# A change to a kernel

A Trainium2 kernel in raw Bass. Each change is traced through the code before it is run; then its result is given, and at the end why.

## The inputs

From the reference program:

~~~python
D_MODEL = 1024
BATCH = 1
SEQ = 512
DEPTH = 1
N_MEM = 256
CONV_CH = D_MODEL
CONV_WIDTH = 31
N_HEADS = 8
HEAD_DIM = D_MODEL // N_HEADS
ATTN_W = N_HEADS * HEAD_DIM
IDX_HEADS = 8
IDX_DIM = 64
TOPK_MAX = 256
Q_BLOCK = 128
X_HEADS = 4
X_HEAD_DIM = 128
X_W = X_HEADS * X_HEAD_DIM
D_FF = 4 * D_MODEL
EPS = 1e-6
IN_SIZES = (CONV_CH, CONV_CH, ATTN_W, ATTN_W, ATTN_W, IDX_HEADS * IDX_DIM, IDX_DIM, IDX_HEADS, D_MODEL, D_MODEL)
IN_WIDTH = sum(IN_SIZES)
ML_HEADS = 4
ML_QK = 64
ML_V = 128
ML_CONV = 4
ML_CHUNK = 64
MLA_HEADS = 8
MLA_NOPE = 64
MLA_ROPE = 32
MLA_V = 64
MLA_Q_RANK = 256
MLA_KV_RANK = 128
ROPE_THETA = 10000.0
D_FF_2 = 4 * D_MODEL
ML_WIDTH = ML_HEADS * ML_V
MLA_WIDTH = MLA_HEADS * MLA_V
MIX_WIDTH = ML_WIDTH + MLA_WIDTH
QK_COLS = 2 * ML_HEADS * ML_QK
GATE_COLS = 2 * ML_HEADS
IN_WIDTH_2 = QK_COLS + 2 * ML_WIDTH + GATE_COLS + MLA_Q_RANK + MLA_KV_RANK + MLA_ROPE
_drawn_inputs = setup_inputs
def setup_inputs(seed=0):
    out = dict(first_inputs(seed))
    for name, value in second_inputs(seed + 1).items():
        if name != "x":
            out[name + "_2"] = value
    return out
def setup_inputs(seed=0):
    import zlib
    import numpy as np
    out = dict(_drawn_inputs(seed))
    spreads = {}
    factors = {'norm_mix_g': 3.359,
     'b_gate': 8.0,
     'conv_ln_g': 5.128,
     'conv_ln_b': 5.342,
     'norm_x_g': 8.0,
     'norm_mem_g': 8.0,
     'conv_b_2': 15.195,
     'q_norm_2': 7.379,
     'kv_norm_2': 2.695,
     'norm_ffn_g': 4.187,
     'ml_head_norm_2': 7.511}
    for name, (base, spread) in spreads.items():
        noise = np.random.default_rng([zlib.crc32(name.encode()), seed]).standard_normal(out[name].shape)
        drawn = base * np.exp(spread * noise) if base else spread * noise
        out[name] = jnp.asarray(drawn.astype(out[name].dtype))
    for name, factor in factors.items():
        out[name] = (out[name] * factor).astype(out[name].dtype)
    return out
~~~

## The kernel

This version passes the check below. Parts that the changes do not touch are left out, as marked.

~~~python
from contextlib import ExitStack
import numpy as np
import concourse.bass as bass
from concourse import mybir
ALU = mybir.AluOpType
ACT = mybir.ActivationFunctionType
AX = mybir.AxisListType
F32 = mybir.dt.float32
F32R = mybir.dt.float32r
I32 = mybir.dt.int32
P = 128
D = 1024
KB = D // P
T = 512
TB = T // P
# ... lines 16 to 34 left out
RING = 4
AHEAD = 3
# ... lines 37 to 44 left out
CH = {}
_n = 0
for _name, _count in STAGES:
    CH[_name] = _n
# ... lines 49 to 53 left out
O = {}
_n = 0
for _name, _count in OUTS:
    O[_name] = _n
# ... lines 58 to 60 left out
WHOLE = 4
# ... lines 62 to 82 left out
NCONST = _n
EPS_COL, INV_COL, SIGN_COL, ONE_COL = 0, 1, 2, 3
# ... lines 85 to 95 left out
ml_floor ml_gated ml_hi ml_inv ml_mrow ml_ones ml_out ml_ready ml_root ml_s ml_sT ml_saved ml_scaled ml_sq
ml_turned ml_var norm2 o_gated o_hi o_ready o_scaled o_turned ox_first pT_copied pT_ready p_inv p_ready p_scaled
pad_zeroed post_added post_first post_scaled post_summed pv_done q_moved q_roped q_zeroed qi_split qk_pad
# ... lines 99 to 105 stand in the diff
BESIDE = [3, 3, 2, 4, 4, 4, 4, 3, 3, 2, 0, 2, 2, 2, 1, 1, 2, 1, 2, 1, 1, 1, 2, 1, 2, 1, 1, 1]
BESIDE_DONE = {2: 0, 4: 1, 6: 2, 9: 3, 15: 4, 21: 5, 27: 6}
BESIDE_BANK = 7
# ... lines 109 to 112 left out
KEYS_AT = {0: (1,), 4: (2, 3), 8: (4, 5), 10: (6, 7)}
GATES_AT = 1
EARLY_GATES = 13
# ... lines 116 to 122 stand in the diff
MEM_SUMS_AT = 4
def program(nc, stream, xT, memT, cols_in, consts_in, pos_in, out):
    with ExitStack() as ctx:
        def sem(name):
            return ctx.enter_context(nc.semaphore(name))
        def at(name, shape, offset, dt=F32):
            return nc.alloc_sbuf_tensor_at(name, shape, dt, offset=offset)
        W0, A0, B0, C0 = 2048, 34816, 67584, 101376
        G0, H0, QK0, BIAS0, KX0, TMP0, CON0 = 134144, 166912, 183296, 191488, 199680, 207872, 220160
# ... lines 132 to 148 left out
        rstd = at("rstd", [P, T], QK0)
        ssq = at("ssq", [P, T], QK0 + 2048)
        sq = at("sq", [P, 2, T], QK0 + 4096)
# ... lines 152 to 158 left out
        small0 = CON0 + 1792 + NCONST * 4
        top8 = at("top8", [P, 3, 8], small0)
        wiT = at("wiT", [P, TB, IDX_HEADS], small0 + 96)
# ... lines 162 to 167 stand in the diff
        rtcol = at("rtcol", [P, TB], small0 + 448)
        gcols = at("gcols", [P, 2, TB, ML_HEADS], small0 + 2528)
        fcols = at("fcols", [P, TB, ML_HEADS], small0 + 2656)
        mcol = at("mcol", [P, 4, TB], small0 + 2720)
        ncol = at("ncol", [P, TB], small0 + 2784)
        spread = at("spread", [P, TB, P], TMP0 + 8192)
        x_raw = at("x_raw", [P, KB, T], G0)
        xu_hi = at("xu_hi", [P, KB, T], C0, F32R)
        xu_lo = at("xu_lo", [P, KB, T], C0 + 16384, F32R)
        mem_raw = at("mem_raw", [P, KB, M], G0 + 16384)
        mem_sq = at("mem_sq", [P, KB, M], G0 + 24576)
# ... lines 179 to 232 left out
        mixed = at("mixed", [P, KB, T], C0)
# ... lines 234 to 241 left out
        ones = con("ones", P)
        eps = con("misc", 1, EPS_COL)
        ps = [ctx.enter_context(nc.psum_tensor(f"bank{i}", [P, 512], F32)) for i in range(8)]
        STAT = 4
        raw_landed = [sem(f"raw_landed{i}") for i in range(RING)]
        w_hi_done = sem("w_hi_done")
        w_lo_done = sem("w_lo_done")
# ... lines 249 to 257 left out
        sems = {n: sem(n) for n in SEMAPHORES.split()}
# ... lines 259 to 288 left out
        def _(sp):
# ... lines 290 to 302 left out
            for h in range(2):
                t = slice(h * HT, h * HT + HT)
                for i in range(KB):
                    if i in POOL_ADDS:
                        sp.wait_ge(sems["y_pool"], h * len(POOL_ADDS) + POOL_ADDS.index(i) + 1)
                    else:
                        sp.wait_ge(sems["y_written"], h * len(vector_adds) + vector_adds.index(i) + 1)
# ... lines 310 to 312 left out
        def _(pool):
            nc.gpsimd.memset(conv_in[:, :, 0:PAD], 0.0).then_inc(sems["pad_zeroed"], 1)
            def remainder(c, j):
                pool.wait_ge(w_hi_done, c + 1)
                nc.gpsimd.tensor_tensor(w_lo[:, j, :], w_raw[:, j, :], w_hi[:, j, :].bitcast(F32),
                                        ALU.subtract).then_inc(w_lo_done, 1)
# ... lines 319 to 325 left out
            pool.wait_ge(w_lo_done, CH["CQ"] // RING * RING)
# ... lines 327 to 331 left out
            pool.wait_ge(w_lo_done, CH["OA"])
# ... lines 333 to 336 left out
            def second_residual(unit, steps):
                pool.wait_ge(sems["rstd_ready"], 8)
                pool.wait_ge(sems["s_ready"], 4 * MLA_G + unit + 1)
                for i in steps:
                    j = i % KB
                    if i < KB:
                        gain = col("norm_final_g", j).to_broadcast([P, T])
                        nc.gpsimd.tensor_tensor(res[:, j, :], res[:, j, :], gain, ALU.mult).then_inc(sems["x2_gained"], 1)
                    else:
                        pool.wait_ge(sems["x2_gained"], j + 1)
                        nc.gpsimd.tensor_tensor(res[:, j, :], res[:, j, :], rstd[:, :], ALU.mult
                                                ).then_inc(sems["x2_done"], 1)
# ... lines 349 to 356 left out
            for c in range(CH["OM"], CH["WO"] + 1):
                remainder(c, c % RING)
# ... lines 359 to 361 left out
            remainder(CH["WO"] + 1, 1)
# ... lines 363 to 365 left out
            remainder(CH["WO"] + 2, 2)
            ml_lo(2)
            remainder(CH["WO"] + 3, 3)
            ml_lo(3)
# ... lines 370 to 383 stand in the diff
            for h in range(2):
                t = slice(h * HT, h * HT + HT)
                for j in POOL_ADDS:
                    pool.wait_ge(sems["y_scaled"], h * KB + j + 1)
                    nc.gpsimd.tensor_tensor(y_out[:, j, t], ffy[:, j, t], res[:, j, t], ALU.add
                                            ).then_inc(sems["y_pool"], 1)
        @block.tensor
        def _(pe):
            def mm(o, l, r, start=True, stop=True):
                return nc.tensor.matmul(o, l, r, start=start, stop=stop)
            def three(o, wh, wl, xh, xl, start, stop):
                mm(o, wh, xh, start, False)
# ... lines 396 to 402 left out
            def chunk(c, slot, o, bank, hi, lo, width=T, ready=None, base=0, first=None, ks=range(KB)):
                if ks[0] == 0:
                    pe.wait_ge(w_lo_done, c + 1)
# ... lines 406 to 414 left out
            def stage(name, n, hi, lo, width=T, ready=None, base=0):
                c0, o0 = CH[name], O[name]
                if n <= RING:
                    for j in range(n):
                        chunk(c0 + j, (c0 + j) % RING, o0 + j, (o0 + j) % RING, hi, lo, width,
                              ready if j == 0 else None, base)
                    return
                with pe.Fori(0, n // RING) as i:
                    for j in range(RING):
                        chunk(RING * i + c0 + j, (c0 + j) % RING, RING * i + (o0 + j), (o0 + j) % RING,
                              hi, lo, width, ready if j == 0 else None, base, first=o0 + j)
# ... lines 426 to 435 stand in the diff
                            k = 2 * t + kk
                            if ready is not None and b == 0:
                                pe.wait_ge(ready, base + k + 1)
                            o = ps[(o0 + b) % RING][:, :]
                            xh, xl = hi[:, k, b * P:(b + 1) * P], lo[:, k, b * P:(b + 1) * P]
                            wh, wl = w_slot(w_hi, slot, kk, T), w_slot(w_lo, slot, kk, T)
                            mm(o, xh, wh, k == 0, False)
                            mm(o, xh, wl, False, False)
                            m = mm(o, xl, wh, False, k == KB - 1)
                        if t == RING - 1 and b < blocks - 1:
                            m.then_inc(sems["rows_done"], 1)
                    m.then_inc(chunk_done, 1)
            def stat(n, bank, parts, width=T):
                for k, (s, v, part) in enumerate(parts):
                    if s is not None:
                        pe.wait_ge(s, v)
                    m = mm(ps[bank][:, 0:width], ones, part, k == 0, k == len(parts) - 1)
                m.then_inc(sems["stat_ready"], 1)
# ... lines 454 to 469 left out
            def attend(G0, n_heads, score, value, hook=None):
# ... lines 471 to 485 left out
                def values_out(n):
# ... lines 487 to 491 left out
                    for kb in range(nk):
                        m = mm(out_of(G)[0][:, qb * P:(qb + 1) * P], value(G, kb),
# ... lines 494 to 497 left out
                for n in range(n_units):
                    if n + 2 < n_units:
                        scores(n + 2)
                    if hook is not None:
                        hook(n)
                    turn(n)
                    if n >= 1:
# ... lines 505 to 512 stand in the diff
                return beside
            def first_values():
                pe.wait_ge(w_hi_done, 1)
                for kk in range(2):
                    w = slice(kk * T, (kk + 1) * T)
                    pe.wait_ge(sems["start_hi"], kk + 1)
                    for b in range(TB):
                        mm(ps[b][:, :], xu_hi[:, kk, b * P:(b + 1) * P], w_hi[:, 0, w], kk == 0, False)
                pe.wait_ge(w_lo_done, 1)
                for kk in range(2):
                    w = slice(kk * T, (kk + 1) * T)
                    for b in range(TB):
                        mm(ps[b][:, :], xu_hi[:, kk, b * P:(b + 1) * P], w_lo[:, 0, w], False, False)
                for kk in range(2):
                    w = slice(kk * T, (kk + 1) * T)
                    pe.wait_ge(sems["start_ready"], kk + 1)
                    for b in range(TB):
# ... lines 530 to 537 stand in the diff
                    for tb in range(TB):
                        m = nc.tensor.transpose(ps[5][:, tb * IDX_HEADS:(tb + 1) * IDX_HEADS],
                                                wi_rows[0:IDX_HEADS, tb * P:(tb + 1) * P],
                                                ident[0:IDX_HEADS, 0:IDX_HEADS])
                    m.then_inc(sems["wi_turned"], 1)
                    pe.wait_ge(sems["ki_split"], 4)
                elif j == 2:
# ... lines 545 to 554 left out
            def mem_keys(j, part):
                c, o = CH["MK"] + j, O["MK"] + j
                ks = (range(0, 3), range(3, 6), range(6, 8))[part]
                chunk(c, c % RING, o, o % RING, mem_hi, mem_lo, M, sems["start_ready"] if j == 0 else None, 2 * KB,
                      ks=ks)
            def mem_values(t, b):
                c, o = CH["MV"] + t, O["MV"] + b
                if b == 0:
                    pe.wait_ge(w_lo_done, c + 1)
# ... lines 564 to 576 left out
            for n in range(3 * IDX_HEADS):
# ... lines 578 to 584 left out
                mm(o, qi_parts[:, h, b], ki_lo[:, h % 2, keys], False, True).then_inc(sems["logits_ready"], 1)
# ... lines 586 to 603 left out
            def dsa_hook(n):
                filler, ks = (n - 2) // 2, range(4 * (n % 2), 4 * (n % 2) + 4)
# ... lines 606 to 613 left out
            def ln_total(n):
                pe.wait_ge(sems["ln_added"], (KB - 1) * n)
                mm(ps[STAT][:, :], ones, ln_rstd[:, :]).then_inc(sems["ln_sum"], 1)
# ... lines 617 to 625 left out
            def xq_chunk(h, ks=range(KB)):
# ... lines 627 to 629 left out
                chunk(CH["QX"] + h, (CH["QX"] + h) % RING, None, (3, 0, 1, 3)[h], b_hi, b_lo,
                      ready=sems["hg_ready"] if h == 0 else None, ks=ks)
# ... lines 632 to 636 left out
            stat(2, STAT, [(sems["ssq_added"], KB, ssq[:, :])])
# ... lines 638 to 645 left out
            for j in range(XH):
                c = CH["OX"] + j
                pe.wait_ge(w_lo_done, c + 1)
                for r in range(2):
# ... lines 650 to 654 left out
                        m = three(ps[o % RING][:, :], w_slot(w_hi, c % RING, r * XH + k),
                                  w_slot(w_lo, c % RING, r * XH + k), xo_hi[:, k, :], xo_lo[:, k, :],
                                  k == 0, k == XH - 1)
# ... lines 658 to 664 stand in the diff
                    chunk(g * 16 + (c0 + j), (c0 + j) % RING, g * 16 + (o0 + j), (o0 + j) % RING, hi, lo, T,
# ... lines 666 to 673 stand in the diff
                        ff_chunk(g, j, sems["f_ready"] if j == KB else None, g * KB + 32 * s)
# ... lines 675 to 684 stand in the diff
            stage("CKV", 1, a_hi, a_lo)
            stage("KR", 1, a_hi, a_lo)
            pe.wait_ge(sems["rt_done"], 1)
            for tb in range(TB):
                m = nc.tensor.transpose(ps[6][:, tb * P:(tb + 1) * P], ssq[:, tb * P:(tb + 1) * P], ident)
            m.then_inc(sems["rt_turned"], 1)
            for j in range(4):
# ... lines 692 to 694 left out
                else:
                    chunk(c, c % RING, o, o % RING, a_hi, a_lo, ks=range(4))
                    stat(6, STAT, [(sems["cq_squared"], k + 1, cq_sq[:, k, :]) for k in range(2)])
                    stat(7, 5, [(sems["cq_squared"], 3, cq_sq[:, 2, :])])
                    chunk(c, c % RING, o, o % RING, a_hi, a_lo, ks=range(4, KB))
            for t in range(2):
                c = CH["UQ"] + t
                pe.wait_ge(w_lo_done, c + 1)
                for j in range(4):
# ... lines 704 to 711 left out
                    if j < 3:
                        m.then_inc(sems["uq_out"], 1)
                m.then_inc(chunk_done, 1)
            c = CH["UKV"]
            pe.wait_ge(w_lo_done, c + 1)
# ... lines 717 to 739 left out
            def values_step(tb, k):
                c, o = CH["VM"] + k // 2, O["VM"] + tb
                if tb == 0 and k % 2 == 0:
                    pe.wait_ge(w_lo_done, c + 1)
# ... lines 744 to 753 left out
                elif k == KB - 1:
                    m.then_inc(sems["vm_rows"], 1)
# ... lines 756 to 760 left out
            def beside(n):
                for u in range(sum(BESIDE[:n]), sum(BESIDE[:n + 1])):
                    if u < TB * KB:
                        values_step(u // KB, u % KB)
                    else:
                        gate_step(u // KB - TB, u % KB)
# ... lines 767 to 864 left out
            def wo_step(j, i):
                c, o, k = CH["WO"] + j, O["WO"] + j, order[i]
                if i == 0:
                    pe.wait_ge(w_lo_done, c + 1)
# ... lines 869 to 886 left out
                    if u < 12:
                        wo_step(u // 6, u % 6)
            for j in range(KB):
# ... lines 890 to 899 stand in the diff
                if ks[0] == 0:
                    if a == 0:
                        pe.wait_ge(w_lo_done, c + 1)
                    bank_free(o)
                for k in ks:
                    m = three(ps[o % RING][:, a:b], w_slot(w_hi, c % RING, k), w_slot(w_lo, c % RING, k),
                              b_hi[:, k, a:b], b_lo[:, k, a:b], k == 0, k == KB - 1)
                if ks[-1] == KB - 1:
                    m.then_inc(chunk_done if a > 0 else sems["half_done"], 1)
            def end_sums(h):
                n = LAST_PART[h]
                pe.wait_ge(sems["part_ssq"], added(n))
                pe.wait_ge(sems["rstd_ready"], 10)
                for tb in range(2 * h, 2 * h + 2):
                    b = slice(tb * P, (tb + 1) * P)
                    mm(ps[(STAT, 6)[h]][:, tb:tb + 1], ssq[:, b], ones[:, 0:1], True, False)
                    if tb == 2 * h:
                        pe.wait_ge(sems["part_sq"], n + 1)
                    m = mm(ps[(STAT, 6)[h]][:, tb:tb + 1], sq[:, (KB - 1) % 2, b], ones[:, 0:1], False, True)
                m.then_inc(sems["half_sums"], 1)
# ... lines 920 to 937 left out
        def _(act):
# ... lines 939 to 945 left out
            def round_to(c):
                while rounded[0] <= min(c + AHEAD, CHUNKS - 1):
                    n = rounded[0]
                    round_chunk(n, n % RING, n // RING + 1)
                    rounded[0] += 1
            def root(n, dst, bank, scale, width=T, sums=None):
                if sums is None:
                    act.wait_ge(sems["stat_ready"], n + 1 if n < 9 else n)
                else:
                    act.wait_ge(*sums)
                A.activation(dst, ps[bank][:, 0:width], ACT.Sqrt, bias=eps, scale=scale).then_inc(sems["stat_root"], 1)
# ... lines 957 to 962 left out
            def attend(G0, n_heads, hook=None, after=None):
# ... lines 964 to 995 left out
                out_hi(G0 + n_heads - 1)
            act.dma_start(cols[:, :], cols_in).then_inc(cols_landed, 16)
            round_to(-AHEAD)
            act.wait_ge(cols_landed, 16)
            for i in range(RING):
                act.wait_ge(x_landed[i], 16)
                for k in (2 * i, 2 * i + 1):
                    A.activation(xu_hi[:, k, :], x_raw[:, k, :], ACT.Copy, scale=col("norm_mix_g", k)
                                 ).then_inc(sems["start_hi"], 1)
                if i < RING - 1:
                    round_to(i + 1 - AHEAD)
                for k in (2 * i, 2 * i + 1):
# ... lines 1008 to 1015 stand in the diff
                        act.wait_ge(sems["rows_done"], half * (TB - 1) + b + 1)
                    else:
                        act.wait_ge(chunk_done, CH["V"] + 4 * half + 4)
                    if half == 0 and b == 0:
                        act.wait_ge(sems["rstd_ready"], 1)
                    A.activation(values[:, b, half * T:(half + 1) * T], ps[(O["V"] + 4 * half + b) % RING][:, :], ACT.Copy,
# ... lines 1022 to 1092 left out
                A.copy(dst, ps[n % 2][:, :]).then_inc(evac_act, 1)
            def dsa_hook(n):
                if n >= 3 and n % 2 == 1:
# ... lines 1096 to 1101 stand in the diff
            round_to(CH["AO"])
            act.wait_ge(evac_act, DVE_FROM)
            for j in range(EARLY_GATES - KB, KB):
                A.activation(gate_a[:, j, :], gate_a[:, j, :], ACT.Sigmoid).then_inc(sems["gates_late"], 1)
            for k in range(KB):
                act.wait_ge(sems["centred"], k + 1)
                A.activation(ln_sq[:, k, :], conv_io[:, k, :], ACT.Square).then_inc(sems["ln_squared"], 1)
# ... lines 1109 to 1112 left out
            A.activation(ln_rstd[:, :], ps[STAT][:, :], ACT.Sqrt, bias=eps, scale=1.0 / D).then_inc(sems["ln_root"], 1)
# ... lines 1114 to 1132 left out
                A.copy(a_hi[:, j, :], gate_c[:, j, :]).then_inc(sems["mix_hi"], 1)
            def residual(e, hset, i, gain, dst_hi, done, src=None, gain_g=None):
                src = res if src is None else src
# ... lines 1136 to 1146 stand in the diff
                    A.activation(sq_g[:, :], src[:, i, :], ACT.Square, scale=gain_g).then_inc(sems["res_sqg"], 1)
            for j in range(KB):
                round_to(CH["MX"] + j)
                residual(0, 0, j, col("norm_x_g", j), b_hi, (evac_dve, O["MX"] + j + 1 - DVE_FROM))
            round_to(CH["QX"])
            root(2, rstd[:, :], STAT, 1.0 / D)
            round_to(CH["QX"] + 1)
            def x_hook(n):
                if n in (4, 8):
                    round_to(CH["QX"] + 2 + (n - 4) // 4)
            attend(X_G, XH, x_hook)
# ... lines 1158 to 1163 stand in the diff
                for j in range(upto):
                    if beside is not None:
                        beside(j)
                    n = g * 16 + (c0 + j)
                    if not isinstance(n, int):
                        m = c0 + j + AHEAD
# ... lines 1170 to 1172 left out
                    if j < KB:
# ... lines 1174 to 1178 left out
                        A.activation(ff_f[:, j % 2, :], ff_t[:, j % 2, :], ACT.Square).then_inc(sems["f_sq"], 1)
# ... lines 1180 to 1183 left out
            def feed_forward(name, s, last, beside=None, upto=2 * KB):
                ff_group(name, s, 0, beside=beside)
                with act.Fori(1, FF_GROUPS - 1) as g:
                    ff_group(name, s, g)
                rounded[0] = CH[name] + 16 * (FF_GROUPS - 1) + AHEAD
                ff_group(name, s, FF_GROUPS - 1, last, upto=upto)
# ... lines 1190 to 1205 left out
            A.activation(sq[:, 0, :], sq[:, 0, :], ACT.Sqrt, bias=eps).then_inc(sems["stat_root"], 1)
            round_to(CH["CKV"])
            for i in range(3):
                act.wait_ge(evac_dve, O["CQ"] + i + 1 - DVE_FROM)
                A.activation(cq_sq[:, i, :], cq[:, i, :], ACT.Square).then_inc(sems["cq_squared"], 1)
# ... lines 1211 to 1224 left out
            A.activation(gt[g4, 2, :], gt[g4, 2, :], ACT.Exp, scale=-1.0).then_inc(sems["gate_step"], 1)
# ... lines 1226 to 1234 left out
            def open_gate(j):
                act.wait_ge(evac_dve, (O["OA"] if j == 0 else O["OM"] + j - 1) + 1 - DVE_FROM)
                half = half_gain[:, j:j + 1]
# ... lines 1238 to 1241 left out
            for t in range(2):
                c, o = CH["UQ"] + t, O["UQ"] + 4 * t
                round_to(c)
                act.wait_ge(sems["uq_out"], 3 * t + 3)
# ... lines 1246 to 1293 left out
            def ml_hook(n):
# ... lines 1295 to 1297 left out
                if n == GATES_AT + 1:
                    act.wait_ge(sems["gcols_done"], 1)
                    A.activation(fcols[:, :, :], gcols[:, 1, :, :], ACT.Exp, scale=-1.0).then_inc(sems["floors_done"], 1)
# ... lines 1301 to 1304 left out
                for i, j in enumerate(SILU_AT.get(n, ())):
                    act.wait_ge(sems["ml_conv"], 2 * ML_TAPS * (1 + (n > 4)))
                    if j >= 2:
                        if j == 3:
                            act.wait_ge(sems["qk_silu"], 3)
                        A.activation(k_tanh[:, :], qk_ml[:, j, :], ACT.Tanh, scale=0.5).then_inc(sems["qk_tanh"], 1)
                        continue
                    act.wait_ge(sems["q_zeroed"], 2 * (j + 1))
                    for e in range(2):
                        r = slice(ML_QK * e, ML_QK * e + ML_QK)
                        A.activation(q_ml[2 * j + e][r, :], qk_ml[r, j, :], ACT.Tanh, scale=0.5
                                     ).then_inc(sems["qk_tanh"], 1)
# ... lines 1317 to 1350 left out
            for j in range(KB):
                round_to(CH["WO"] + j)
                if j < KB - 1:
                    residual(3, None, j, None, None, (evac_dve, O["WO"] + j + 1 - DVE_FROM), src=mixed)
                else:
                    act.wait_ge(chunk_done, CH["WO"] + j + 1)
# ... lines 1357 to 1372 stand in the diff
                c = slice(2 * h, 2 * h + 2)
                act.wait_ge(sems["half_sums"], h + 1)
                A.activation(ncol[:, c], ps[(STAT, 6)[h]][:, c], ACT.Sqrt, bias=eps, scale=1.0 / D
                             ).then_inc(sems["half_rooted"], 1)
            feed_forward("FF2", 1, lambda i, o: end_square(i), upto=KB + WHOLE)
            round_to(CHUNKS - 1 - AHEAD)
            for n in range(WHOLE, KB):
# ... lines 1380 to 1385 left out
        def _(dve):
# ... lines 1387 to 1401 left out
            def out_lo(G):
                o, hi, lo = out_of(G)
                dve.wait_ge(sems["o_hi"], G + 1)
                V.tensor_tensor(lo, o, hi.bitcast(F32), ALU.subtract).then_inc(sems["o_ready"], 1)
            def attend(G0, n_heads, hook=None):
                n_units = 4 * n_heads
                def mask(n):
# ... lines 1409 to 1415 left out
                    V.tensor_tensor_reduce(o, o, bias_of(G, qb), -scale_of(G), -TAKEN,
                                           ALU.add, ALU.min, negmax[:, b:b + 1]).then_inc(sems["s_masked"], 1)
                def normalise(n):
                    U, G, qb = 4 * G0 + n, G0 + n // 4, n % 4
# ... lines 1420 to 1423 left out
                    dve.wait_ge(sems["p_inv"], U + 1)
                    V.tensor_scalar(p, p, rowinv[:, b:b + 1], None, ALU.mult).then_inc(sems["p_scaled"], 1)
                mask(0)
# ... lines 1427 to 1438 stand in the diff
                V.tensor_tensor(a_lo[:, k, :], x_raw[:, k, :], a_hi[:, k, :].bitcast(F32), ALU.subtract
                                ).then_inc(sems["start_ready"], 1)
            def add_start(k):
# ... lines 1442 to 1444 left out
                V.tensor_tensor(x_sq[:, 0, :], x_sq[:, 0, :], x_sq[:, k, :], ALU.add).then_inc(sems["squares_added"], 1)
# ... lines 1446 to 1497 left out
            dve.wait_ge(sems["wi_turned"], 1)
            V.tensor_copy(wiT[:, :, :], ps[5][:, 0:TB * IDX_HEADS].rearrange("p (t h) -> p t h", t=TB)
                          ).then_inc(sems["wi_copied"], 1)
            split_queries(3)
            dve.wait_ge(sems["wi_copied"], 1)
            for n in range(3 * IDX_HEADS):
# ... lines 1504 to 1506 left out
                if h == 0:
                    keys = (qb + 1) * P
                    V.scalar_tensor_tensor(out=s, in0=r, scalar=w, in1=con("bias", keys, T - keys), op0=ALU.mult,
                                           op1=ALU.add).then_inc(sems["score_added"], 1)
# ... lines 1511 to 1516 left out
            for _ in range(TOPK // 8):
                for b in range(1, TB):
                    if steps >= 3:
                        dve.wait_ge(sems["topk_step"], steps - 2)
                    V.max(top8[:, b - 1, :], score[:, b, 0:(b + 1) * P]).then_inc(sems["topk_step"], 1)
                    steps += 1
                for b in range(1, TB):
                    dve.wait_ge(sems["topk_step"], steps - 2)
                    s = score[:, b, 0:(b + 1) * P]
                    V.match_replace(s, top8[:, b - 1, :], s, TAKEN).then_inc(sems["topk_step"], 1)
                    steps += 1
            dve.wait_ge(sems["topk_step"], steps)
# ... lines 1529 to 1534 left out
            with dve.Fori(0, pairs) as r:
# ... lines 1536 to 1541 left out
                for k in range(TAPS):
                    for e in range(2):
# ... lines 1544 to 1546 left out
                        if k == 0:
                            dve.wait_ge(sems["gated"], 2 * r + (e + 1))
                            V.tensor_scalar(acc, u, w, cols[:, bass.ds(2 * r + (COL["conv_b"] + e), 1)],
                                            ALU.mult, ALU.add).then_inc(sems["tap_done"], 1)
# ... lines 1551 to 1596 left out
            def ln_add(k, src):
                dve.wait_ge(sems["ln_added"], k - 1 + (KB - 1) * (src is ln_sq))
# ... lines 1599 to 1625 left out
            for k in range(KB + 2):
                if k < KB:
                    V.scalar_tensor_tensor(out=conv_io[:, k, :], in0=ps[STAT][:, :], scalar=-1.0 / D,
                                           in1=conv_io[:, k, :], op0=ALU.mult, op1=ALU.add).then_inc(sems["centred"], 1)
# ... lines 1630 to 1653 left out
            for j in range(KB):
# ... lines 1655 to 1658 left out
                V.tensor_tensor(gate_c[:, j, :], gate_c[:, j, :], gate_a[:, j, :], ALU.add).then_inc(sems["mix_added"], 1)
# ... lines 1660 to 1662 left out
            def add_square(e, i):
# ... lines 1664 to 1666 left out
                dve.wait_ge(sems["res_sq"], KB * e + i + 1)
                if i == 0:
                    V.tensor_copy(ssq[:, :], sq[:, 0, :]).then_inc(sems["ssq_added"], 1)
                else:
                    dve.wait_ge(sems["ssq_added"], n)
                    V.tensor_tensor(ssq[:, :], ssq[:, :], sq[:, i % 2, :], ALU.add).then_inc(sems["ssq_added"], 1)
# ... lines 1673 to 1705 left out
            def ff_group(name, s, g, dst, last=None, beside=None, upto=2 * KB):
                c0, o0 = CH[name], O[name]
# ... lines 1708 to 1732 left out
            def feed_forward(name, s, dst, last, beside=None, upto=2 * KB):
                ff_group(name, s, 0, dst, beside=beside)
                with dve.Fori(1, FF_GROUPS - 1) as g:
                    ff_group(name, s, g, dst)
                ff_group(name, s, FF_GROUPS - 1, dst, last, upto=upto)
# ... lines 1738 to 1752 left out
            def rotary(j):
# ... lines 1754 to 1757 left out
                if KB < j < KB + 3:
# ... lines 1759 to 1762 left out
                    src = ang
                    for i, part in enumerate((PI_HI, PI_MID, PI_LO)):
                        stepwise(V.scalar_tensor_tensor(out=dst, in0=kq, scalar=-part, in1=src, op0=ALU.mult,
                                                        op1=ALU.add), n + 3 + i)
                        src = dst
# ... lines 1768 to 1800 left out
            def qk_tap(pair, k):
                for e, j in enumerate((pair, pair + 2)):
# ... lines 1803 to 1808 left out
                    else:
                        dve.wait_ge(sems["ml_conv"], 2 * ML_TAPS * pair + 2 * (k - 1) + e + 1)
                        V.scalar_tensor_tensor(out=qk_ml[:, j, :], in0=x, scalar=w, in1=qk_ml[:, j, :],
                                               op0=ALU.mult, op1=ALU.add).then_inc(sems["ml_conv"], 1)
# ... lines 1813 to 1844 left out
            for t in range(2):
                o = O["UQ"] + 4 * t
                for i, table in enumerate((cosT, sinT)):
                    dve.wait_ge(sems["uq_out"], 3 * t + i + 1)
# ... lines 1849 to 1852 left out
                V.tensor_tensor(qrot[:, t, :], rot[:, 0, :], rot[:, 1, :], ALU.add).then_inc(sems["rope_q"], 1)
# ... lines 1854 to 1868 left out
            def beside_out(i):
                bank = ps[BESIDE_BANK][:, :]
                if i < TB:
                    if i < TB - 1:
                        dve.wait_ge(sems["vm_rows"], i + 1)
# ... lines 1874 to 1881 left out
            def ml_score_step(h, st):
# ... lines 1883 to 1893 left out
                if st == 8:
# ... lines 1895 to 1906 left out
                    V.scalar_tensor_tensor(out=mcol[:, 2, :], in0=mcol[:, 2, :], scalar=1.0 / ML_V,
                                           in1=mcol[:, 1, :], op0=ALU.mult, op1=ALU.add).then_inc(sems["ml_var"], 1)
# ... lines 1909 to 1931 left out
            def twice_silu(pair, out, x, t, n):
                dve.wait_ge(sems["qk_tanh"], 3 * pair + n + 1)
# ... lines 1934 to 1968 left out
            def latent_mask(n):
# ... lines 1970 to 1972 left out
                V.tensor_tensor_reduce(o, o, bias_of(MLA_G + n // 4, n % 4), -scale_of(MLA_G), -TAKEN,
                                       ALU.add, ALU.min, negmax[:, n % 2:n % 2 + 1]).then_inc(sems["s_masked"], 1)
# ... lines 1975 to 1992 left out
            V.tensor_tensor(gt[g4, 3, :], gt[g4, 3, :], gt[g4, 4, :], ALU.add).then_inc(sems["gates_done"], 1)
# ... lines 1994 to 2014 left out
            for j in range(KB):
                dve.wait_ge(chunk_done, CH["WO"] + j + 1)
                if j == KB - 1:
                    dve.wait_ge(sems["res_sq"], 4 * KB)
                V.tensor_copy(mixed[:, j, :], wo_bank(j)[:, :]).then_inc(evac_dve, 1)
                add_square(3, j)
            token_scales(8, 2)
            for j in range(KB):
                V.scalar_tensor_tensor(out=mixed[:, j, :], in0=mixed[:, j, :], scalar=col("norm_post_mix_2", j),
                                       in1=ps[5][:, :], op0=ALU.mult, op1=ALU.mult).then_inc(sems["post_scaled"], 1)
                if j == 0:
                    dve.wait_ge(sems["x2_done"], KB)
                    dve.wait_ge(sems["post_scaled"], 1)
                    V.tensor_tensor(res[:, 0, :], res[:, 0, :], mixed[:, 0, :], ALU.add).then_inc(sems["post_first"], 1)
                if j >= 2:
# ... lines 2030 to 2035 stand in the diff
                if n in LAST_PART:
                    return
                dve.wait_ge(sems["part_sq"], n + 1)
                if n == 0:
                    V.tensor_copy(ssq[:, :], sq[:, 0, :]).then_inc(sems["part_ssq"], 1)
                else:
                    dve.wait_ge(sems["part_ssq"], added(n - 1))
                    V.tensor_tensor(ssq[:, a:b], ssq[:, a:b], sq[:, n % 2, a:b], ALU.add
                                    ).then_inc(sems["part_ssq"], 1)
            def end_out(n):
                j, a, b = PARTS[n]
                o = O["FF2"] + 56 + n
                if n < KB:
                    dve.wait_ge(sems["half_done"], n - WHOLE + 1)
# ... lines 2050 to 2052 left out
                V.tensor_tensor(ffy[:, j, a:b], ps[o % RING][:, a:b], ffy[:, j, a:b], ALU.add).then_inc(evac_dve, 1)
            def end_spread(h):
                c = ncol[:, 2 * h:2 * h + 2]
                dve.wait_ge(sems["half_rooted"], h + 1)
# ... lines 2057 to 2061 left out
            def scale_end(h, k):
# ... lines 2063 to 2065 left out
                V.scalar_tensor_tensor(out=ffy[:, k, t], in0=ffy[:, k, t], scalar=col("norm_post_mlp_2", k),
                                       in1=ps[(5, 7)[h]][:, t], op0=ALU.mult, op1=ALU.mult
                                       ).then_inc(sems["y_scaled"], 1)
            def add_last(h, k):
                t = slice(h * HT, h * HT + HT)
                if k not in POOL_ADDS:
                    dve.wait_ge(sems["y_scaled"], h * KB + k + 1)
                    V.tensor_tensor(y_out[:, k, t], ffy[:, k, t], res[:, k, t], ALU.add).then_inc(sems["y_written"], 1)
# ... lines 2074 to 2105 left out
def _stream(i):
    w1, w2 = i["w_in"][0], i["w_in_2"][0]
    kv, chunks = i["wx_kv"][0], []
    def blocks(w, n, c0=0):
# ... lines 2110 to 2140 left out
    def feed_forward(up, down):
        for g in range(FF_GROUPS):
            blocks(up, KB, D * g)
            blocks(down[D * g:D * (g + 1)], KB)
# ... lines 2145 to 2228 left out
~~~

## The check

Each version is built for the chip and then run in the instruction-level simulator with its race detector on. The run must end, and the outputs must be finite and agree with the reference within bounds. A version can fail by a data race, a semaphore race, a deadlock, NaN or inf, wrong values, a read of memory that it has not written, or a refusal by the build. The simulator fills memory that was never written with NaN and refuses most reads of bytes that still belong to an earlier tile. The race detector takes semaphore waits and drains, with what follows from them, as order. Queue order serves between TensorE's matmuls and transposes, except in the row-tile case below; on another engine it does not order a compute instruction's write after an earlier compute instruction's read, whatever the distance. It also counts as data races, when nothing orders them, two engines on one PSUM bank and 32-partition quadrant, reads included; two matmuls from different row tiles of one tiling mode into one bank and quadrant; and two Pool instructions in which different Q7 cores both read or both write the same 16 partitions, the cores being counted from each operand's start partition. A wait on an engine's compute instruction covers its earlier compute instructions. Most reads of SBUF or PSUM bytes last written under another tensor's name are refused, padding included.

## Change 1, to the kernel above

~~~diff
--- before.py
+++ after.py
@@ -99,7 +99,7 @@
 qk_rows_zeroed qk_silu relu_ready res_sq res_sqg rope_done rope_q rope_step row_step rows_done rstd_ready
 rt_cols rt_done rt_turned s_masked s_ready scales_ready score_added sines spread_done squares
 squares_added ssq_added ssqg_added start_hi start_ready start_scaled stat_ready stat_root tap_done topk_done
-topk_step uq_out vm_rows wi_copied wi_turned x2_done x2_gained y_pool y_scaled y_written half_done half_rooted half_sums part_sq part_ssq qk_tanh
+topk_step uq_out vm_rows wi_copied wi_turned x2_done x2_gained y_pool y_scaled y_written half_done half_rooted half_sums part_sq part_ssq qk_tanh post_tree
 """
 ML_EVERY, ML_START = 7, 3
 ML_END = ML_EVERY * (ML_HEADS - 1) + ML_START + 13
@@ -116,7 +116,7 @@
 CONV_LATE = 2
 CONV_EARLY = KB - CONV_LATE
 SHARED_TAPS = 21
-LATE_TAPS = [3] * 8 + [2] * 24
+LATE_TAPS = [0, 2] + [3] * 10 + [2] * 20
 LN_ADD_AT = {4: 1, 8: 2, 12: 3, 16: 4, 20: 5, 24: 6, 31: 7}
 LN_VAR_AFTER = 2
 MEM_SCALE_AT = 26
@@ -162,6 +162,7 @@
         rowmax = at("rowmax", [P, 2], small0 + 224)
         negmax = at("negmax", [P, 2], small0 + 256)
         rowsum = at("rowsum", [P, 2], small0 + 288)
+        table_first = at("table_first", [P, 1], small0 + 416)
         rowinv = at("rowinv", [P, 4], small0 + 320)
         g2g = at("g2g", [P, KB], small0 + 352)
         half_gain = at("half_gain", [P, ML_HEADS], small0 + 384)
@@ -370,14 +371,13 @@
             with pool.Fori(mix + 1, last) as i:
                 for j in range(RING):
                     remainder(RING * i + j, j)
-            for j in range(AHEAD):
+            for j in range(RING):
                 remainder(CH["FF2"] + j, j)
             for j in range(1, KB):
                 pool.wait_ge(sems["post_scaled"], j + 1)
                 pool.wait_ge(sems["x2_done"], KB)
                 nc.gpsimd.tensor_tensor(res[:, j, :], res[:, j, :], mixed[:, j, :], ALU.add
                                         ).then_inc(sems["post_added"], 1)
-            remainder(CH["FF2"] + AHEAD, AHEAD)
             with pool.Fori(last + 1, CHUNKS // RING) as i:
                 for j in range(RING):
                     remainder(RING * i + j, j)
@@ -426,10 +426,11 @@
             def token_major(c0, o0, blocks, hi, lo, ready=None, base=0, beside=None, first=0):
                 for t in range(first, RING):
                     slot = (c0 + t) % RING
-                    if beside is not None:
-                        beside(t)
-                    pe.wait_ge(w_lo_done, c0 + t + 1)
                     for b in range(blocks):
+                        if beside is not None:
+                            beside(t, b)
+                        if b == 0:
+                            pe.wait_ge(w_lo_done, c0 + t + 1)
                         if t == 0:
                             bank_free(o0 + b)
                         for kk in range(2):
@@ -505,8 +506,8 @@
                         values_out(n - 1)
                 values_out(n_units - 1)
             def x_scales(part, when):
-                def beside(t):
-                    if t == when:
+                def beside(t, b):
+                    if (t, b) == when:
                         if part == 0:
                             pe.wait_ge(consts_landed, 16)
                         token_scales((sems["squares_added"], KB - 1), x_sq[:, 0, :], 1, part)
@@ -530,8 +531,8 @@
                         m = mm(ps[b][:, :], xu_lo[:, kk, b * P:(b + 1) * P], w_hi[:, 0, w], False, False)
                 m.then_inc(chunk_done, 1)
             first_values()
-            token_major(CH["V"], O["V"], TB, xu_hi, xu_lo, sems["start_ready"], 0, x_scales(0, 3), first=1)
-            token_major(CH["V"] + 4, O["V"] + 4, TB, xu_hi, xu_lo, beside=x_scales(1, 0))
+            token_major(CH["V"], O["V"], TB, xu_hi, xu_lo, sems["start_ready"], 0, x_scales(0, (3, 2)), first=1)
+            token_major(CH["V"] + 4, O["V"] + 4, TB, xu_hi, xu_lo, beside=x_scales(1, (0, 0)))
             stage("KI", 1, a_hi, a_lo, T, sems["start_ready"], KB)
             for j in range(4):
                 if j == 3:
@@ -658,7 +659,7 @@
                     if r == 0:
                         m.then_inc(sems["ox_first"], 1)
                 m.then_inc(chunk_done, 1)
-            def feed_forward(name, s, hset, norm, upto=2 * KB):
+            def feed_forward(name, s, hset, norm, norm_at, upto=2 * KB):
                 c0, o0 = CH[name], O[name]
                 def ff_chunk(g, j, ready=None, base=0, ks=range(KB)):
                     hi, lo = (a_hi, a_lo) if j < KB else (b_hi, b_lo)
@@ -666,8 +667,11 @@
                           ready, base, first=o0 + j, ks=ks)
                 for k in range(KB):
                     ff_chunk(0, 0, sems["hg_ready"], KB * hset, range(k, k + 1))
-                    norm(k)
-                for j in range(1, 2 * KB):
+                    ff_chunk(0, 1, ks=range(k, k + 1))
+                ff_chunk(0, 2, ks=range(norm_at))
+                norm()
+                ff_chunk(0, 2, ks=range(norm_at, KB))
+                for j in range(3, 2 * KB):
                     ff_chunk(0, j, sems["f_ready"] if j == KB else None, 32 * s)
                 with pe.Fori(1, FF_GROUPS - 1) as g:
                     for j in range(2 * KB):
@@ -675,10 +679,9 @@
                 g = FF_GROUPS - 1
                 for j in range(upto):
                     ff_chunk(g, j, sems["f_ready"] if j == KB else None, g * KB + 32 * s)
-            def norm_ffn(k):
-                if k == KB - 1:
-                    stat(3, STAT, [(sems["ssq_added"], 2 * KB, ssq[:, :])])
-            feed_forward("FF1", 0, 1, norm_ffn)
+            def norm_ffn():
+                stat(3, STAT, [(sems["ssq_added"], 2 * KB, ssq[:, :])])
+            feed_forward("FF1", 0, 1, norm_ffn, 1)
             stage("CQ", 2, a_hi, a_lo, ready=sems["hg_ready"], base=2 * KB)
             stat(4, STAT, [(sems["ssq_added"], 3 * KB, ssq[:, :])])
             stat(5, 5, [(sems["ssqg_added"], KB, ssq_g[:, :])])
@@ -890,10 +893,10 @@
                 for i in range(6 if j < 2 else 0, KB):
                     wo_step(j, i)
             token_scales((sems["ssq_added"], 4 * KB - 1), ssq, 2, last=((sems["res_sq"], 4 * KB), sq[:, (KB - 1) % 2, :]))
-            def norm_pre_mlp(k):
-                pe.wait_ge(sems["res_sq"], 4 * KB + k + 1)
-                mm(ps[STAT][:, :], ones, sq[:, k % 2, :], k == 0, k == KB - 1).then_inc(sems["post_summed"], 1)
-            feed_forward("FF2", 1, 3, norm_pre_mlp, upto=KB + WHOLE)
+            def norm_pre_mlp():
+                pe.wait_ge(sems["post_tree"], 3)
+                mm(ps[STAT][:, :], ones, mixed[:, 0, :]).then_inc(sems["post_summed"], 1)
+            feed_forward("FF2", 1, 3, norm_pre_mlp, 5, upto=KB + WHOLE)
             def end_part(n, ks=range(KB)):
                 j, a, b = PARTS[n]
                 c, o = CHUNKS - KB + j, O["FF2"] + 56 + n
@@ -1008,8 +1011,8 @@
                     A.activation(x_sq[:, k, :], x_raw[:, k, :], ACT.Square).then_inc(sems["squares"], 1)
             round_to(CH["V"] + 1)
             act.wait_ge(consts_landed, 16)
+            round_to(CH["V"] + 2)
             root(0, ncol[:, :], STAT, 1.0 / D, TB)
-            round_to(CH["V"] + 2)
             def values_out(half):
                 for b in range(TB):
                     if b < TB - 1:
@@ -1096,6 +1099,8 @@
                     empty_qk(4 + (n - 2) // 2)
             for n in range(4):
                 empty_qk(n)
+                if n == 2:
+                    A.activation(table_first[:, :], eps, ACT.Exp)
             attend(DSA_G, HEADS, dsa_hook)
             act.wait_ge(sems["pv_done"], 4 * X_G)
             act.dma_start(res[:, :, :], xT).then_inc(x_again, 16)
@@ -1136,11 +1141,9 @@
                 act.wait_ge(*done)
                 if dst_hi is not None:
                     A.activation(dst_hi[:, i, :], src[:, i, :], ACT.Copy, scale=gain).then_inc(sems["hg_hi"], 1)
-                if e == 4 and i >= 2:
-                    act.wait_ge(sems["post_summed"], i - 1)
-                elif KB * e + i >= 2:
-                    act.wait_ge(sems["ssq_added"], KB * e + i - 1 - ((e, i) == (4, 1)))
-                A.activation(sq[:, i % 2, :], src[:, i, :], ACT.Square).then_inc(sems["res_sq"], 1)
+                if e < 4 and KB * e + i >= 2:
+                    act.wait_ge(sems["ssq_added"], KB * e + i - 1)
+                A.activation(sq[:, i % 2, :] if e < 4 else mixed[:, i, :], src[:, i, :], ACT.Square).then_inc(sems["res_sq"], 1)
                 if gain_g is not None:
                     if i >= 1:
                         act.wait_ge(sems["ssqg_added"], i)
@@ -1158,6 +1161,7 @@
             for j in range(KB):
                 round_to(CH["OX"] + j // 2)
                 residual(1, 1, j, col("norm_ffn_g", j), a_hi, (evac_dve, O["OX"] + j + 1 - DVE_FROM))
+            round_to(CH["FF1"])
             root(3, rstd[:, :], STAT, 1.0 / D)
             def ff_group(name, s, g, last=None, beside=None, upto=2 * KB):
                 c0, o0 = CH[name], O[name]
@@ -1357,16 +1361,15 @@
                     act.wait_ge(sems["ssq_added"], 4 * KB - 2)
                     A.activation(sq[:, j % 2, :], ps[(O["WO"] + j) % RING][:, :], ACT.Square).then_inc(sems["res_sq"], 1)
             root(8, ncol[:, :], STAT, 1.0 / D, TB)
+            round_to(CH["FF2"])
             for j in range(KB):
                 residual(4, 3, j, col("norm_pre_mlp_2", j), a_hi,
                          (sems["post_added"], j) if j else (sems["post_first"], 1))
-            root(9, rstd[:, :], STAT, 1.0 / D, sums=(sems["post_summed"], KB))
+            root(9, rstd[:, :], STAT, 1.0 / D, sums=(sems["post_summed"], 1))
             def end_square(n):
                 j, a, b = PARTS[n]
                 act.wait_ge(evac_dve, O["FF2"] + 56 + n + 1 - DVE_FROM)
-                if n < 2:
-                    act.wait_ge(sems["post_summed"], KB - 1 + n)
-                else:
+                if n >= 2:
                     act.wait_ge(sems["part_ssq"], added(n - 2))
                 A.activation(sq[:, n % 2, a:b], ffy[:, j, a:b], ACT.Square).then_inc(sems["part_sq"], 1)
             def end_root(h):
@@ -1427,12 +1430,12 @@
                 mask(1)
                 for n in range(n_units):
                     normalise(n)
+                    if n % 4 == 1 and n >= 5:
+                        out_lo(G0 + n // 4 - 1)
                     if n + 2 < n_units:
                         mask(n + 2)
                     if hook is not None:
                         hook(n)
-                    if n % 4 == 0 and n >= 4:
-                        out_lo(G0 + n // 4 - 1)
                 out_lo(G0 + n_heads - 1)
             def split_x(k):
                 dve.wait_ge(sems["start_hi"], KB + k + 1)
@@ -2030,6 +2033,11 @@
                     split_residual(3, j - 2, col("norm_pre_mlp_2", j - 2), a_hi, a_lo)
             for j in range(KB - 2, KB):
                 split_residual(3, j, col("norm_pre_mlp_2", j), a_hi, a_lo)
+            dve.wait_ge(sems["res_sq"], 5 * KB)
+            for n, half in enumerate((4, 2, 1)):
+                V.tensor_tensor(mixed[:, 0:half, :], mixed[:, 0:half, :], mixed[:, half:2 * half, :], ALU.add
+                                ).then_inc(sems["post_tree"], 1)
+                dve.wait_ge(sems["post_tree"], n + 1)
             inverse(9, rstd[:, :])
             def add_part(n):
                 _, a, b = PARTS[n]
~~~

### Trace

1. The hunks, in order.
 - `SEMAPHORES` gains `post_tree`.
 - `LATE_TAPS` changes its schedule.
 - `table_first` [P,1] is placed at `small0 + 416`.
 - Pool: the FF2+3 remainder moves ahead of the `post_added` adds.
 - `token_major`: `beside(t, b)` is called per block, and the weight wait sits at `b == 0`.
 - `x_scales` takes pairs: (3, 2) and (0, 0).
 - PE `feed_forward`: chunks 0 and 1 interleave by k, chunk 2 is split around `norm()`, and the loop starts at 3.
 - `norm_ffn` runs once; `norm_pre_mlp` becomes one matmul on `mixed[:, 0, :]`.
 - ACT: `round_to(V+2)` goes ahead of `root(0)`; there is a dummy Exp; the e = 4 squares go to `mixed`; `round_to(FF1)` and `round_to(FF2)` are added; `root(9)` waits for 1; `end_square` loses a wait.
 - DVE: `out_lo` moves in `attend`, and a three-step tree follows the splits.

2. `LATE_TAPS`: old sum 8·3 + 24·2 = 72 over 32 entries. New: 0 + 2 + 30 + 40 = 72 over 2 + 10 + 20 = 32. The running sums are 20 against 24 after eight entries, 32 against 32 after twelve, and equal from there on. The adds at 4 and 8 concern channels 1 and 2, whereas the late taps belong to the last channels, the last two (`CONV_LATE = 2`) among them. The consuming lines are left out; what is printed shows only a delay.

3. `table_first`: `half_gain` is [P,4] at 384, ending at 400; `rtcol` starts at 448. Bytes 416 to 420 lie between. The Exp reads `eps`, for which ACT waited at `consts_landed`, and writes SBUF fp32. No printed line reads `table_first`, and nobody else writes it.

4. `token_major`, first half, runs t = 1, 2, 3. At (3, 2), PE has issued t = 3 for blocks 0 and 1, so it has met `start_ready` 8. Could `start_ready` 8 need `root(0)`? It follows `start_hi`, which ACT issues in the loop over i before any root, so it does not. The scales go to `STAT` = bank 4, while the open groups hold banks 2 and 3, so no `first_mm` clears another's bits. For every t, b = 0 comes first and its weight wait still precedes its matmuls.

5. ACT's `round_to(V+2)` rounds chunk 5 into slot 1, which needs chunk 1 finished. PE finishes t = 1 before (3, 2) and before anything that needs `root(0)`. Part 1 at (0, 0) of the second half runs ahead of the chunk-4 wait, as `beside(0)` did. No cycle.

6. PE `feed_forward` for FF1. At k = 0, chunk 0 waits for `hg_ready` 9, then chunk 1 waits for `w_lo_done` FF1+2. ACT rounds FF1+1 at `round_to(OX + 2)`, j = 4 of the residual loop. Does ACT reach j = 4 without PE's chunk 1? Its residuals wait on `evac_dve` of OX outputs and on `ssq_added`, both from DVE over finished OX matmuls. It does. Chunk 2 needs FF1+2, rounded at j = 6. Chunk 3 needs FF1+3, rounded by the new `round_to(FF1)`, which needs only OX's last chunk. Banks o0, o0+1, o0+2 modulo 4 differ, so the interleaved groups do not meet; `stat(3)` writes bank 4. Chunk 0 increments `chunk_done` at k = 7 before chunk 1 does, so the count keeps its order. Chunk 1 has no `ready`, but chunk 0 at the same k waited just before.

7. FF2 and Pool. Pool now subtracts FF2+3 before its adds, waiting for `w_hi_done` FF2+4. Would ACT supply that only after `post_added`, closing a cycle? The new `round_to(CH["FF2"])` stands after `root(8)` and before the `residual(4, ...)` loop, the first place ACT waits on `post_first` or `post_added`. It rounds FF2+3 once the last WO chunk is done, which PE completes before `token_scales`. Pool then proceeds to j = 1. The cycle is absent. `w_lo_done` still counts FF2+0 to FF2+3 in order, and a later `round_to` finds `rounded[0]` already advanced.

8. Squares into `mixed`. ACT at i writes `mixed[:, i, :]` after `post_added` ≥ i (i ≥ 1), i.e. after Pool's add of index i, the last reader. For i = 0 it waits for `post_first`, after DVE's add. ACT's own earlier reads of `mixed` for the e = 3 squares lead through `res_sq`, DVE, the token scales, `post_scaled` and Pool back to this wait, so queue order is not relied on. The name stays `mixed`.

9. The tree. DVE waits for `res_sq` ≥ 40. Five residuals of 8 give 40; the e = 3 set is 7 plus the PSUM square. Step n = 0 adds `[0:4]` and `[4:8]`, n = 1 `[0:2]` and `[2:4]`, n = 2 `[0:1]` and `[1:2]`; each waits for its own `post_tree` before the next. The Trainium skill says the DRAIN after every VectorE op does not make a same-engine read after write safe; `dve.wait_ge(sems["post_tree"], n + 1)` supplies the order. Output equals in0 exactly, and both inputs start at partition 0.

10. PE waits for `post_tree` 3 after chunk 2's first five k, then makes one fp32 matmul into bank 4. Its old reader, `root(8)`, is ordered by ACT → `res_sq` → DVE → `post_tree`. DVE's tree needs no FF2 matmul: it follows the splits, which need `hg_hi` from ACT and the sums. `root(9)` waits for 1, the only increment. Anything later placed at C0 by ACT or by DVE follows `root(9)` or `inverse(9)`, after the matmul's read.

11. `end_square` with n < 2 has lost its wait. Who last read `sq`? `sq` is no longer written for e = 4; the last readers are DVE's add and PE's `token_scales(... last=...)`, which reads slot 1. Both precede `root(8)` on ACT through `ssq_added` and the matmul's semaphore. The e = 4 removal of the `ssq_added` wait likewise leaves no `sq` write behind.

12. `out_lo` in `attend`: now at n = 5, 9, ..., giving heads 0, 1, ..., h−2, the same set as n = 4, 8, .... At n = 5 it waits for `o_hi` of head 0, from PE's `values_out(3)`, issued after `turn(4)`; normalise(4) and mask(6) are done by then. The old position also came before mask(7), so ACT had to reach `out_hi` without it. If PE's `values_out(4)` needs `o_ready`, its preceding `turn(5)` needs normalise(5), which DVE issues before `out_lo`. ACT's body is left out; nothing printed makes normalise(5) need `o_ready`.

13. Forecast. The riskiest access is the square into `mixed` while Pool may read it, closed by `(sems["post_added"], j) if j else (sems["post_first"], 1)`; next is Pool's earlier remainder, closed by `round_to(CH["FF2"])`. Arithmetic changes only in summation order. No fault was found, so the version should pass; some doubt remains over the unseen hooks and address lines.

Verdict before the run: it passes the check (chance of passing: 86 in 100).

### Result

The version passed the check.

## Why change 1 passed

A near version read memory that it had not written, or went out of bounds:

~~~text
RuntimeError: Attempt to read data for sbuf tensor half_gain_84 (id: 41) accessed memory that's potentially conflicting with
  - table_first_81 (line 129, 
~~~

From that version to this one:

~~~diff
--- before.py
+++ after.py
@@ -163,5 +163,5 @@
         negmax = at("negmax", [P, 2], small0 + 256)
         rowsum = at("rowsum", [P, 2], small0 + 288)
-        table_first = at("table_first", [P, 1], small0 + 384)
+        table_first = at("table_first", [P, 1], small0 + 416)
         rowinv = at("rowinv", [P, 4], small0 + 320)
         g2g = at("g2g", [P, KB], small0 + 352)
~~~

The easiest place to break was the address of the new one-column tile that receives the dummy `ACT.Exp`. `half_gain` is [P, 4] fp32 at `small0 + 384`, bytes 384 to 400 per partition; the next tensor, `rtcol`, starts at 448. `table_first = at("table_first", [P, 1], small0 + 416)` takes bytes 416 to 420, a gap that no printed `small0` tensor touches.

The near version put the tile at `small0 + 384`, on the first four bytes of `half_gain`. The `ACT.Exp` write then left those bytes last written under `table_first`. Its message names both tensors: a read of `half_gain` met bytes potentially conflicting with `table_first`. The reader is likely `half = half_gain[:, j:j + 1]` in `open_gate`; the message names no instruction, and the write of `half_gain` is left out.

The deciding rule comes from the check and the message: most reads of bytes last written under another tensor's name are refused. `at(...)` takes a hand-given offset, and the run shows that the overlap was not refused before the simulator's read. If `half_gain` is written before the Exp, its first column would hold an exponential on a chip as well; that is not run.

The trace in hindsight. The forecast was right. Step 3 decided it: "`half_gain` is [P,4] at 384, ending at 400; `rtcol` starts at 448. Bytes 416 to 420 lie between." The recount agrees, and the near run shows what happens without that gap. Step 13 ranked the square into `mixed` as the riskiest access; the message shows that the address carried a risk of its own. Steps 2 and 12 rested partly on left-out lines, the tap consumer and ACT's `attend` body; the pass settles both doubts for the simulator.

To carry over. When a change adds a small scratch tile at a hand-given SBUF offset, add up the bytes of the neighbouring tensors and check that its range meets none that is read later, even where the tile's own value is never used.
